# A change to a kernel

A Trainium2 kernel in Tile for eight cores. Each change is traced through the code before it is run; then its result is given, and at the end why.

## The inputs

From the reference program:

~~~python
D_MODEL = 1024
BATCH = 1
SEQ = 512
DEPTH = 2
D_MIX = D_MODEL
A_WIDTH = D_MIX // 2
B_WIDTH = D_MIX - A_WIDTH
A_HEADS = 4
A_HEAD_DIM = A_WIDTH // A_HEADS
CHUNK = 128
B_HEADS = 4
B_VAL_DIM = B_WIDTH // B_HEADS
B_KEY_DIM = B_VAL_DIM // 2
QK_WIDTH = B_HEADS * B_KEY_DIM
GATE_RANK = 16
GATE_NORMALIZER = 16.0
N_IN = 2 * A_WIDTH + 2 * QK_WIDTH + 2 * B_WIDTH + 2 * GATE_RANK
D_FF = 2816
CONV_WIDTH = 3
EPS = 1e-6
kernel_name = "hybrid_gmlp_gla_convffn_encoder"
_drawn_inputs = setup_float32
def setup_float32(seed: int = 0) -> dict:
    key = jax.random.key(0)
    ks = jax.random.split(key, 20)
    f32 = jnp.float32
    nrm = lambda k, shape, scale: jax.random.normal(k, shape, f32) * scale
    return {
        "x": nrm(ks[0], (BATCH, SEQ, D_MODEL), 1.0),
        "g_mix": 1.0 + nrm(ks[1], (DEPTH, D_MODEL), 0.02),
        "w_in": nrm(ks[2], (DEPTH, D_MODEL, N_IN), D_MODEL ** -0.5),
        "w_s": nrm(ks[3], (DEPTH, A_HEADS, CHUNK, CHUNK), CHUNK ** -0.5),
        "b_s": 1.0 + nrm(ks[4], (DEPTH, A_HEADS, CHUNK), 0.1),
        "ln_g": 1.0 + nrm(ks[5], (DEPTH, A_HEADS, A_HEAD_DIM), 0.02),
        "ln_b": nrm(ks[6], (DEPTH, A_HEADS, A_HEAD_DIM), 0.02),
        "w_gate_f": nrm(ks[7], (DEPTH, GATE_RANK, QK_WIDTH), GATE_RANK ** -0.5),
        "b_gate_f": nrm(ks[8], (DEPTH, QK_WIDTH), 0.1),
        "w_gate_b": nrm(ks[9], (DEPTH, GATE_RANK, QK_WIDTH), GATE_RANK ** -0.5),
        "b_gate_b": nrm(ks[10], (DEPTH, QK_WIDTH), 0.1),
        "g_gla": 1.0 + nrm(ks[11], (DEPTH, B_HEADS, B_VAL_DIM), 0.02),
        "w_out": nrm(ks[12], (DEPTH, D_MIX, D_MODEL), D_MIX ** -0.5),
        "g_ffn": 1.0 + nrm(ks[13], (DEPTH, D_MODEL), 0.02),
        "w_up": nrm(ks[14], (DEPTH, D_MODEL, 2 * D_FF), D_MODEL ** -0.5),
        "conv_w": nrm(ks[15], (DEPTH, CONV_WIDTH, 2 * D_FF), CONV_WIDTH ** -0.5),
        "conv_b": nrm(ks[16], (DEPTH, 2 * D_FF), 0.02),
        "w_down": nrm(ks[17], (DEPTH, D_FF, D_MODEL), D_FF ** -0.5),
        "g_final": 1.0 + nrm(ks[18], (D_MODEL,), 0.02),
    }
def setup_float32(seed=0):
    import zlib
    import numpy as np
    out = dict(_drawn_inputs(seed))
    spreads = {}
    factors = {'ln_g': 4.7,
     'ln_b': 4.745,
     'b_gate_f': 3.6,
     'b_gate_b': 3.343,
     'g_gla': 5.315,
     'g_ffn': 2.988,
     'conv_b': 3.093,
     'g_final': 2.906}
    for name, (base, spread) in spreads.items():
        noise = np.random.default_rng([zlib.crc32(name.encode()), seed]).standard_normal(out[name].shape)
        drawn = base * np.exp(spread * noise) if base else spread * noise
        out[name] = __import__('jax').numpy.asarray(drawn.astype(out[name].dtype))
    for name, factor in factors.items():
        out[name] = (out[name] * factor).astype(out[name].dtype)
    return out
def setup_inputs():
    return {k: jnp.asarray(v).astype(jnp.bfloat16) for k, v in setup_float32(0).items()}
~~~

## The kernel

This version passes the check below. Parts that the changes do not touch are left out, as marked.

~~~python
import ml_dtypes
import numpy as np
import concourse.bass as bass
from concourse import mybir
S = 512
HW_TILES = ((0, 128), (128, 128), (256, 96))
D_FF = 2816
EPS = 1e-6
ALL8 = ("core_a", "core_b", "hbm")
HEAD = ("core_a", "core_b")
LNEXP = "natural_log_exp_and_others"
GELU = "gelu_and_others"
def input_shard_spec():
    return {
        "x": (None, None, ALL8),
        "g_mix": (None, ALL8),
        "g_ffn": (None, ALL8),
        "g_final": (ALL8,),
        "w_out": (None, None, ALL8),
        "w_down": (None, None, ALL8),
        "w_s": (None, HEAD, None, None),
        "b_s": (None, HEAD, None),
# ... lines 23 to 31 left out
    bf = ml_dtypes.bfloat16
# ... lines 33 to 52 left out
def kernel(tc, ins, outs):
    nc = tc.nc
    bf = mybir.dt.bfloat16
    f32 = mybir.dt.float32
    i32 = mybir.dt.int32
    A = mybir.ActivationFunctionType
    O = mybir.AluOpType
    out = outs[0]
    PE, ACT, DVE, POOL, SP = nc.tensor, nc.scalar, nc.vector, nc.gpsimd, nc.sync
# ... lines 62 to 76 left out
    with es:
# ... lines 78 to 80 left out
        wk1 = es.enter_context(tc.sbuf_pool(name="wk1", bufs=1))
        psp = es.enter_context(tc.psum_pool(name="psp", bufs=8))
        def ps(name, dt=f32):
            if dt == f32:
                return psp.tile([128, 512], f32, name=name, tag="ps")
            return psp.tile([128, 1024], dt, name=name, tag="ps")
        E = mybir.EngineType
# ... lines 88 to 91 left out
        wz = cst.tile([128, 512], bf, name="wz")
        DVE.memset(wz[:], 0.0)
        def warm(n):
            p = ps("warm")
            for _ in range(n):
                PE.matmul(p[:], wz[:, 0:128], wz[:], start=True, stop=True)
        warm(6)
        xin = cst.tile([128, 4, 128], bf, name="xin")
        SP.dma_start(out=xin[:], in_=ins["x"][0].rearrange("(n p) c -> p n c", p=128))
        vga = cst.tile([2, 128], bf, name="vga")
        ACT.dma_start(out=vga[:], in_=ins["g_mix"][:, :])
        ident = cst.tile([128, 128], bf, name="ident")
        SP.dma_start(out=ident[:], in_=ident_d[:, :])
        wkr, wq2, wv, wva, wu, wg = [], [], [], [], [], []
        wgate, wo, wupg, wupv, wdn = [], [], [], [], []
        for l in range(2):
            wkr.append(big.tile([128, 8, 96], bf, name=f"wkr{l}"))
            wq2.append(big.tile([128, 8, 128], bf, name=f"wq2{l}"))
            wva.append(big.tile([128, 8, 128], bf, name=f"wva{l}"))
            wv.append(big.tile([128, 8, 128], bf, name=f"wv{l}"))
            wu.append(big.tile([128, 8, 128], bf, name=f"wu{l}"))
            wg.append(big.tile([128, 8, 128], bf, name=f"wg{l}"))
            wo.append(big.tile([128, 2, 4, 128], bf, name=f"wo{l}"))
            wupg.append(big.tile([128, 8, 352], bf, name=f"wupg{l}"))
            wupv.append(big.tile([128, 8, 352], bf, name=f"wupv{l}"))
            wdn.append(big.tile([128, 3, 8, 128], bf, name=f"wdn{l}"))
            t = big.tile([128, 128], bf, name=f"wgate{l}")
            wgate.append(t)
        rT = cst.tile([128, 4, 132], bf, name="rT")
        reset = cst.tile([128, 2, 130], bf, name="reset")
        win = [ins["w_in"][l].rearrange("(k p) c -> p k c", p=128) for l in range(2)]
        def after(ap, src):
            if src is not None:
                POOL.tensor_copy(ap, src)
        def load_gate(l, eng):
            eng.dma_start(out=wgate[l][64:80, 0:64], in_=ins["w_gate_f"][l])
            eng.dma_start(out=wgate[l][80:96, 64:128], in_=ins["w_gate_b"][l])
            eng.dma_start(out=wgate[l][97:98, 0:64], in_=ins["b_gate_f"][l][None, :])
            eng.dma_start(out=wgate[l][97:98, 64:128], in_=ins["b_gate_b"][l][None, :])
        def load_kr(l, src=None):
            after(wkr[l][0:1, 0, 0:1], src)
            SP.dma_start(out=wkr[l][:, :, 64:96], in_=win[l][:, :, 2560:2592])
            SP.dma_start(out=wkr[l][:, :, 0:64], in_=win[l][:, :, bass.ds(head_sp * 64 + 1280, 64)])
        def load_seg(t, l, off, src=None):
            after(t[0:1, 0, 0:1], src)
            SP.dma_start(out=t[:], in_=win[l][:, :, bass.ds(head_sp * 128 + off, 128)])
        def load_u(l, src=None):
            load_seg(wu[l], l, 0, src)
        def load_va(l, src=None):
            load_seg(wva[l], l, 512, src)
        def load_q(l, src=None):
            after(wq2[l][0:1, 0, 0:1], src)
            SP.dma_start(out=wq2[l][:, :, 0:64], in_=win[l][:, :, bass.ds(head_sp * 64 + 1024, 64)])
        def load_v(l, src=None):
            load_seg(wv[l], l, 1536, src)
        def load_g(l, src=None):
            load_seg(wg[l], l, 2048, src)
        def load_wo(l, src=None):
            after(wo[l][0:1, 0, 0, 0:1], src)
            SP.dma_start(
                out=wo[l][:], in_=ins["w_out"][l].rearrange("(a h p) c -> p a h c", a=2, h=4)
            )
        def load_up(l, src=None):
            w = ins["w_up"][l].rearrange("(k p) c -> p k c", p=128)
            after(wupg[l][0:1, 0, 0:1], src)
            SP.dma_start(out=wupg[l][:], in_=w[:, :, bass.ds(pid_sp * 352, 352)])
            SP.dma_start(out=wupv[l][:], in_=w[:, :, bass.ds(pid_sp * 352 + D_FF, 352)])
        def load_dn(l, src=None):
            d = ins["w_down"][l].rearrange("(r q) c -> q r c", r=8)
            after(wdn[l][0:1, 0, 0, 0:1], src)
            for j, (o, n) in enumerate(HW_TILES):
                SP.dma_start(out=wdn[l][0:n, j], in_=d[o : o + n])
        load_kr(0)
        load_q(0)
        ones = cst.tile([128, 128], bf, name="ones")
        DVE.memset(ones[:], 1.0)
        ones_e = cst.tile([128, 128], bf, name="ones_e")
        DVE.memset(ones_e[:], 1.0 / 128)
        eps = cst.tile([128, 1], f32, name="eps")
        DVE.memset(eps[:], EPS)
        c8 = cst.tile([8, 128], bf, name="c8")
        DVE.memset(c8[:], 1.0 / 1024)
        sgn = cst.tile([128, 2], f32, name="sgn")
# ... lines 175 to 178 left out
        xg_all = [big.tile([128, 2, 8, 256], bf, name=f"xgall{i}") for i in range(2)] * 2
        ss_all = [big.tile([8, 2, 256], bf, name=f"ssall{i}") for i in range(4)]
        mix_all = [big.tile([128, 8, 2, 256], bf, name=f"mixall{l}") for l in range(2)]
        hid_all = [big.tile([128, 8, 512], bf, name=f"hid_{j}") for j in range(2)] + [
            big.tile([128, 2, 8, 256], bf, name="hid_2")
        ]
        fin_all = xg_all[0][:].rearrange("p a r f -> p (a r f)").rearrange("p (n r c) -> p n r c", n=4, r=8)
        fss_all = big.tile([128, 2, 8, 2], f32, name="fss_all")
# ... lines 187 to 189 left out
        NSEM = 4 * 4 + 2 * 2 + 2 * 4 + 4
        cc = es.enter_context(
            tc.collective(replica_groups=[list(range(8))], shared_outs=shared, sems=NSEM)
        )
        for t in wgate:
            POOL.memset(t[64:128, :], 0.0)
            POOL.memset(t[96:97, :], 30000.0)
        POOL.memset(rT[64:96, :, 0:2], 0.0)
        POOL.memset(rT[64:96, :, 130:132], 0.0)
        POOL.memset(rT[96:98], 1.0)
        POOL.memset(rT[96:97, :, 2:130], 0.0)
        POOL.memset(reset[:], 1.0)
        POOL.memset(reset[:, :, 0:1], 0.0)
        load_gate(0, ACT)
        sem_i = [0]
        def bcast(dst, src, pattern, acquire):
            sem = cc.sems[sem_i[0]]
            sem_i[0] += 1
            inc = cc.remote_dma_broadcast_einops(dst, src, repeat=pattern, remote_sem=sem)
            cc.wait_inc(sem, inc, acquire=[acquire])
        def rsqrt(dst, src, tmp):
            ACT.activation(tmp, src, A.Ln, bias=eps[0 : src.shape[0], :])
            ACT.activation(dst, tmp, A.Exp, scale=-0.5)
        def send_x(i, add):
            ssrs = []
            sqs = []
            for hf in range(2):
                xg = wk.tile([128, 256], bf, name="xg")
                x_new = add(hf, xg)
                bcast(xg_all[i][:, hf], xg[:], "R p f -> S p R f", xg_all[i][:, hf])
                sq = wk.tile([128, 256], bf, name="sq")
                ACT.activation(sq[:], x_new[:], A.Square)
                sqs.append(sq)
            warm(2)
            for hf in range(2):
                pss = ps("pss")
                PE.matmul(pss[0:1, 0:256], ones[:, 0:1], sqs[hf][:], start=True, stop=True)
                ssr = wk.tile([1, 256], bf, name="ssr")
                DVE.tensor_copy(ssr[:], pss[0:1, 0:256])
                bcast(ss_all[i][:, hf], ssr[:], "R p f -> S (R p) f", ss_all[i][:, hf])
                warm(1 if hf == 0 else 3)
            return xg
        def add_into(xT, pxs, g):
            xTg = [wk1.tile([128, 256], f32, name=f"xTg{hf}") for hf in range(2)]
            xn = [wk.tile([128, 256], f32, name=f"xT{hf}") for hf in range(2)]
            for hf in range(2):
                POOL.tensor_scalar(xTg[hf][:], xT[hf][:], g, None, O.mult)
            def add(hf, xg):
                DVE.scalar_tensor_tensor(xg[:], pxs[hf][:, 0:256], g, xTg[hf][:], O.mult, O.add)
                DVE.tensor_tensor(xn[hf][:], pxs[hf][:, 0:256], xT[hf][:], O.add)
                return xn[hf]
            return xn, add
        def recv_rstd(i, hf, rstd):
            prs = ps("prs")
            PE.matmul(prs[:, 0:256], c8[:], ss_all[i][:, hf], start=True, stop=True)
            rln = wk.tile([128, 256], f32, name="rln")
            rsqrt(rstd[:, hf], prs[:, 0:256], rln[:])
# ... lines 247 to 251 left out
        cga = cst.tile([128, 2], f32, name="cga")
        DVE.tensor_copy(cga[:], pga[:, 0:2])
        xT = [wk.tile([128, 256], f32, name=f"xT{hf}") for hf in range(2)]
        def first(hf, xg):
            src = px0[:, hf * 256 : hf * 256 + 256]
            DVE.tensor_scalar(xg[:], src, cga[:, 0:1], None, O.mult)
            DVE.tensor_copy(xT[hf][:], src)
            return xT[hf]
        mark = send_x(0, first)
        mk = mark[0:1, 0:1]
        load_g(0, mk)
        load_u(0)
        load_va(0)
        load_v(0)
        masks = cst.tile([128, 4, 128], bf, name="masks")
        SP.dma_start(out=masks[:], in_=masks_d[:, :].rearrange("p (a i) -> p a i", a=4))
        tab = cst.tile([128, 5, 6], f32, name="tab")
# ... lines 269 to 272 left out
        ws_raw = cst.tile([128, 2, 128], bf, name="ws_raw")
        SP.dma_start(out=ws_raw[:], in_=ins["w_s"][:, 0].rearrange("l i j -> i l j"))
        bs_row = cst.tile([1, 2, 128], bf, name="bs_row")
        SP.dma_start(out=bs_row[:], in_=ins["b_s"][:, 0, :].unsqueeze(0))
        lng = cst.tile([128, 2, 128], bf, name="lng")
        SP.dma_start(out=lng[:], in_=ins["ln_g"][:, 0, :].unsqueeze(0).broadcast_to([128, 2, 128]))
        lnb = cst.tile([128, 2, 128], bf, name="lnb")
        SP.dma_start(out=lnb[:], in_=ins["ln_b"][:, 0, :].unsqueeze(0).broadcast_to([128, 2, 128]))
        vec = cst.tile([5, 128], bf, name="vec")
# ... lines 282 to 285 left out
        cw = cst.tile([8, 2, 352], bf, name="cw")
# ... lines 287 to 297 left out
        wsT = cst.tile([128, 2, 128], bf, name="wsT")
        cwT = cst.tile([128, 2, 3, 8], f32, name="cwT")
        col = cst.tile([128, 5], f32, name="col")
        ghalf = cst.tile([128, 2], f32, name="ghalf")
        def setup_ws():
            p = ps("vecT", bf)
            PE.transpose(p[:, 0:5], vec[:], ident[0:5, 0:5])
            for l in range(2):
                PE.transpose(p[:, 128 + l * 128 : 256 + l * 128], ws_raw[:, l, :], ident[:])
            DVE.tensor_copy(col[:], p[:, 0:5])
            DVE.tensor_scalar(ghalf[:], col[:, 2:4], 0.5, None, O.mult)
            DVE.tensor_copy(wsT[:], p[:, 128:384].rearrange("p (l i) -> p l i", l=2))
        cgh = cst.tile([128, 3, 2], f32, name="cgh")
        def setup_cw():
            p = ps("cwT", bf)
            for gv in range(2):
                for j, (o, n) in enumerate(HW_TILES):
                    PE.transpose(
                        p[0:n, (gv * 3 + j) * 8 : (gv * 3 + j) * 8 + 8], cw[:, gv, o : o + n], ident[0:8, 0:8]
                    )
            for gv in range(2):
                for lo, hi, n in ((0, 2, 128), (2, 3, 96)):
                    DVE.tensor_scalar(
                        cwT[0:n, gv, lo:hi, :],
                        p[0:n, (gv * 3 + lo) * 8 : (gv * 3 + hi) * 8].rearrange("p (j c) -> p j c", c=8),
                        0.5 if gv else 1.0,
                        None,
                        O.mult,
                    )
            for lo, hi, n in ((0, 2, 128), (2, 3, 96)):
                DVE.tensor_scalar(cgh[0:n, lo:hi, :], cwT[0:n, 0, lo:hi, 3:8:4], 0.5, None, O.mult)
        def gate_diag(l):
            t = wk1.tile([128, 3, 3, 128], bf, name="dg")
            for j, (o, n) in enumerate(HW_TILES):
                DVE.tensor_tensor(
                    t[0:n, j],
                    ident[0:n, :].unsqueeze(1).broadcast_to([n, 3, 128]),
                    cwT[0:n, 0, j, 4 * l : 4 * l + 3].unsqueeze(2).broadcast_to([n, 3, 128]),
                    O.mult,
                )
            return t
        for l in range(2):
            xa = xg_all[2 * l]
            pkr = ps("p_kr")
            rstd = wk1.tile([128, 2, 256], bf, name="rstd")
            rln2 = wk1.tile([128, 512], f32, name="rln2")
            for hf in range(2):
# ... lines 345 to 350 left out
                        stop=k == 7,
                    )
                if hf == 0:
                    warm(2)
                    prs = ps("prs")
                    PE.matmul(
                        prs[:], c8[:], ss_all[2 * l][:].rearrange("p a f -> p (a f)"), start=True, stop=True
                    )
                    rsqrt(rstd[:].rearrange("p a f -> p (a f)"), prs[:], rln2[:])
            hT = [big.tile([128, 8, 256], bf, name=f"hT{hf}", tag=f"h{hf}") for hf in range(2)]
            def scale_h(eng, hf, off):
                for r in range(0, 8, 4):
                    eng.tensor_tensor(
                        hT[hf][:, r : r + 4, :],
                        xa[:, bass.ds(off, 1), r : r + 4, :].rearrange("p o r f -> p (o r) f"),
                        rstd[:, bass.ds(off, 1), :].broadcast_to([128, 4, 256]),
                        O.mult,
                    )
            def proj(p, w, m, hf):
                for k in range(8):
                    PE.matmul(
                        p[0:m, hf * 256 : hf * 256 + 256], w[:, k, :], hT[hf][:, k, :], start=k == 0, stop=k == 7
                    )
            DVE.tensor_copy(wq2[l][:, :, 64:128], wq2[l][:, :, 0:64])
            la = wk1.tile([128, 4, 130], f32, name="la")
            ab = wk1.tile([128, 4, 130], f32, name="ab")
            pre = wk1.tile([128, 4, 130], f32, name="pre")
            em = wk1.tile([128, 4, 128], f32, name="em")
            ep = wk1.tile([128, 2, 128], f32, name="ep")
            kb = wk1.tile([64, 512], bf, name="kb")
            pu = ps("p_u")
            u = wk1.tile([128, 256], bf, name="u")
            va = wk1.tile([128, 2, 128], f32, name="va")
            th = wk1.tile([128, 256], f32, name="th")
            vb = wk1.tile([128, 4, 128], bf, name="vb")
            kinv = wk1.tile([128, 4, 128], bf, name="kinv")
            qdec = wk1.tile([128, 2, 128], bf, name="qdec")
            qc = wk1.tile([128, 2, 3, 128], bf, name="qc")
            def kr(dst, lo, n, off):
                DVE.tensor_tensor(
                    dst,
                    pkr[lo : lo + n].rearrange("p (a n i) -> p a n i", a=2, n=2)[:, bass.ds(off, 1)].rearrange(
                        "p o n i -> p (o n) i"
                    ),
                    rstd[lo : lo + n]
                    .rearrange("p a (n i) -> p a n i", n=2)[:, bass.ds(off, 1)]
                    .rearrange("p o n i -> p (o n) i"),
                    O.mult,
                )
            pzs = [None, None]
            def gate_z(c):
                pzs[c] = ps("p_z")
                z = pzs[c][:, 0:260].rearrange("p (n i) -> p n i", n=2)
                PE.matmul(z[0:64], wgate[l][64:98, 0:64], rT[64:98, 2 * c : 2 * c + 2, 1:131], start=True, stop=True)
                PE.matmul(z[64:128], wgate[l][64:98, 64:128], rT[64:98, 2 * c : 2 * c + 2, 0:130], start=True, stop=True)
                a = ab[:, 2 * c : 2 * c + 2, :]
                ACT.activation(a, z, A.Abs)
                ACT.activation(a, a, A.Exp, scale=-1.0)
                ACT.activation(a, a, A.Ln, bias=1.0)
                DVE.scalar_tensor_tensor(la[:, 2 * c : 2 * c + 2, :], z, 0.0, a, O.min, O.subtract)
                DVE.tensor_tensor_scan(
                    pre[:, 2 * c : 2 * c + 2, :].rearrange("p n i -> p (n i)"),
                    reset[:].rearrange("p n i -> p (n i)"),
                    la[:, 2 * c : 2 * c + 2, :].rearrange("p n i -> p (n i)"),
                    0.0,
                    O.mult,
                    O.add,
                )
            pva, pq, pv, pk, pg = ps("p_va"), ps("p_q"), ps("p_v"), ps("p_k"), ps("p_g")
            def raw(p, w):
                for k in range(8):
                    PE.matmul(
                        p[:, 0:256],
                        w[:, k, :],
                        xa[:, bass.ds(half_t, 1), k, :].rearrange("p o f -> p (o f)"),
                        start=k == 0,
                        stop=k == 7,
                    )
            def values(half):
                for n in range(2 * half, 2 * half + 2):
                    for k in range(8):
                        PE.matmul(
                            pv[:, n * 128 : (n + 1) * 128],
                            hT[half][:, k, (n % 2) * 128 : (n % 2) * 128 + 128],
                            wv[l][:, k, :],
                            start=k == 0,
                            stop=k == 7,
                        )
            raw(pq, wq2[l])
            kr(rT[64:96, 0:2, 2:130], 64, 32, half_v)
            kr(rT[64:96, 2:4, 2:130], 64, 32, oth_v)
            scale_h(DVE, 0, half_v)
            scale_h(POOL, 1, oth_p)
            for c, off in ((0, half_v), (1, oth_v)):
                kr(kb[:, c * 256 : c * 256 + 256].rearrange("p (n i) -> p n i", n=2), 0, 64, off)
            gate_z(0)
            gate_z(1)
            raw(pg, wg[l])
            proj(pu, wu[l], 128, 0)
            for n in range(2):
                for k in range(8):
                    PE.matmul(
                        pva[:, n * 128 : (n + 1) * 128],
                        hT[0][:, k, n * 128 : n * 128 + 128],
                        wva[l][:, k, :],
                        start=k == 0,
                        stop=k == 7,
                    )
            for d in range(2):
                PE.matmul(pk[d * 64 : d * 64 + 64, :], ident[0:64, 0:64], kb[:], start=True, stop=True)
            values(0)
            values(1)
            ACT.activation(ep[:], pre[:, 0:2, 1:129], A.Exp, scale=sgn[:, 0:1])
            epr = wk1.tile([128, 2, 128], f32, name="epr")
            POOL.tensor_tensor(
# ... lines 466 to 470 left out
            for c in range(2):
                ACT.activation(
                    em[:, 2 * c : 2 * c + 2], pre[:, 2 * c : 2 * c + 2, 1:129], A.Exp, scale=sgn[:, 1:2]
                )
            def inv(c):
                DVE.tensor_tensor(
                    kinv[:, 2 * c : 2 * c + 2],
                    pk[:, c * 256 : c * 256 + 256].rearrange("p (n i) -> p n i", n=2),
                    em[:, 2 * c : 2 * c + 2],
                    O.mult,
                )
            ct = wk1.tile([128, 6, 4], f32, name="ct")
            DVE.tensor_tensor(
                ct[:],
                tab[:, 0:4, :].rearrange("p t k -> p k t"),
                pre[:, :, 129:130].rearrange("p n o -> p o n").broadcast_to([128, 6, 4]),
                O.mult,
            )
            inv(0)
            cx = wk1.tile([128, 6], f32, name="cx")
            DVE.tensor_reduce(cx[:], ct[:], mybir.AxisListType.X, O.add)
            ce = wk1.tile([128, 6], f32, name="ce")
            ACT.activation(ce[:], cx[:], A.Exp, scale=1.0 / 16)
            ACT.activation(vb[:, 0:2], pv[:, 0:256].rearrange("p (n e) -> p n e", n=2), A.Copy)
            ACT.preload_act_table_set(GELU)
            inv(1)
            DVE.scalar_tensor_tensor(
                qdec[:], pq[:, 0:256].rearrange("p (n i) -> p n i", n=2), 0.125, epr[:], O.mult, O.mult
            )
            cm = wk1.tile([128, 6], f32, name="cm")
# ... lines 501 to 508 left out
            pgs = wk1.tile([128, 256], f32, name="pgs")
            DVE.tensor_tensor(
                pgs[:], pg[:, 0:256], rstd[:, bass.ds(half_v, 1), :].rearrange("p o f -> p (o f)"), O.mult
            )
            pt = ps("p_kt", bf)
            for n in range(4):
                PE.transpose(pt[:, n * 128 : (n + 1) * 128], kinv[:, n, :], ident[:])
            kt = wk1.tile([128, 4, 128], bf, name="kt")
            DVE.tensor_copy(vb[:, 2:4], pv[:, 256:512].rearrange("p (n e) -> p n e", n=2))
            DVE.tensor_copy(kt[:], pt[:, 0:512].rearrange("p (n e) -> p n e", n=4))
            pscs = []
            for d in range(2):
                psc = ps("p_s")
                for c in range(2):
                    PE.matmul(
                        psc[:, c * 128 : (c + 1) * 128],
                        kinv[d * 64 : d * 64 + 64, c, :],
                        qdec[d * 64 : d * 64 + 64, c, :],
                        start=True,
                        stop=True,
                    )
                pscs.append(psc)
            pd = ps("p_d")
            for n in range(4):
                PE.matmul(pd[:, n * 128 : (n + 1) * 128], kt[:, n, :], vb[:, n, :], start=True, stop=True)
            ds = wk1.tile([128, 4, 128], bf, name="ds")
            ACT.activation(va[:], pva[:, 0:256].rearrange("p (n e) -> p n e", n=2), A.Gelu)
            ACT.activation(ds[:], pd[:].rearrange("p (n e) -> p n e", n=4), A.Copy)
            ACT.activation(th[:], pgs[:], A.Tanh, scale=0.5)
            ACT.activation(u[:], pu[:, 0:256], A.Gelu)
            ACT.preload_act_table_set(LNEXP)
            if l == 0:
                setup_ws()
            st = wk1.tile([128, 2, 6], f32, name="st")
            mv = wk1.tile([128, 2, 2], f32, name="mv")
            var = wk1.tile([128, 2], f32, name="var")
            rs = wk1.tile([128, 2], f32, name="rs")
            nt = wk1.tile([128, 2], f32, name="nt")
            sc = wk1.tile([128, 4, 128], bf, name="sc")
            sg = wk1.tile([128, 256], f32, name="sg")
            vc = wk1.tile([128, 2, 128], f32, name="vc")
            vh = wk1.tile([128, 2, 128], bf, name="vh")
            def mask(d):
                DVE.tensor_tensor(
                    sc[:, 2 * d : 2 * d + 2, :],
                    pscs[d][:, 0:256].rearrange("p (a i) -> p a i", a=2),
                    masks[:, 2 * d : 2 * d + 2, :],
                    O.mult,
                )
            def center(n):
                DVE.scalar_tensor_tensor(
                    vc[:, n, :], va[:, n, :], mv[:, n, 0:1], lng[:, l, :], O.subtract, O.mult
                )
            mask(0)
            for n in range(2):
                DVE.bn_stats(st[:, n, :], va[:, n, :])
            for n in range(2):
                DVE.bn_aggr(mv[:, n, :], st[:, n, :])
            mask(1)
            DVE.tensor_scalar(var[:], mv[:, :, 1], EPS, None, O.add)
            center(0)
            DVE.tensor_scalar(rs[:].bitcast(i32), var[:].bitcast(i32), 1, None, O.arith_shift_right)
            center(1)
            DVE.tensor_scalar(
                rs[:].bitcast(i32), rs[:].bitcast(i32), -1.0, float(0x5F3759DF), O.mult, O.add
            )
            for _ in range(2):
                DVE.tensor_tensor(nt[:], rs[:], rs[:], O.mult)
                DVE.scalar_tensor_tensor(nt[:], nt[:], -0.5, var[:], O.mult, O.mult)
                DVE.scalar_tensor_tensor(rs[:], nt[:], 1.5, rs[:], O.add, O.mult)
            for n in range(2):
                DVE.scalar_tensor_tensor(
                    vh[:, n, :], vc[:, n, :], rs[:, n : n + 1], lnb[:, l, :], O.mult, O.add
                )
            DVE.scalar_tensor_tensor(sg[:], th[:], 1.0, pgs[:], O.add, O.mult)
            po = ps("p_o")
            for c in range(2):
                o_ = po[:, c * 128 : (c + 1) * 128]
                others = [m for m in range(4) if m != c]
                PE.matmul(o_, vb[:, c, :], sc[:, c, :], start=True, stop=False)
                PE.matmul(o_, vb[:, c, :], sc[:, 2 + c, :], start=False, stop=False)
                for x, m in enumerate(others):
                    PE.matmul(o_, ds[:, m, :], qc[:, c, x, :], start=False, stop=x == 2)
            so = wk1.tile([128, 256], bf, name="so")
            ACT.activation(so[:], po[:, 0:256], A.Square)
            pm = ps("p_m")
            for n in range(2):
                o_ = pm[:, n * 128 : (n + 1) * 128]
                PE.matmul(o_, ones[0:1, :], bs_row[:, l, :], start=True, stop=False)
                PE.matmul(o_, vh[:, n, :], wsT[:, l, :], start=False, stop=True)
            pn = ps("p_n")
            PE.matmul(pn[:, 0:256], ones_e[:], so[:], start=True, stop=True)
            mxa = wk1.tile([128, 256], bf, name="mxa")
            mxb = wk1.tile([128, 256], bf, name="mxb")
            DVE.tensor_tensor(mxa[:], pm[:, 0:256], u[:], O.mult)
            bcast(mix_all[l][:, :, 0, :], mxa[:], "R p f -> S p R f", mix_all[l][:, :, 0, :])
            ro = wk1.tile([128, 256], f32, name="ro")
            rsqrt(ro[:], pn[:, 0:256], ro[:])
            DVE.scalar_tensor_tensor(sg[:], po[:, 0:256], ghalf[:, l : l + 1], sg[:], O.mult, O.mult)
            DVE.tensor_tensor(mxb[:], ro[:], sg[:], O.mult)
            bcast(mix_all[l][:, :, 1, :], mxb[:], "R p f -> S p R f", mix_all[l][:, :, 1, :])
            if l == 0:
                setup_cw()
            dg = gate_diag(l)
            warm(6)
            pxs = [ps("p_x0"), ps("p_x1")]
            for ab_ in range(2):
                if ab_:
                    warm(2)
                for s in range(2):
                    for h in range(4):
                        PE.matmul(
                            pxs[s][:, 0:256],
                            wo[l][:, ab_, h, :],
                            mix_all[l][:, 2 * h + s, ab_, :],
                            start=ab_ == 0 and h == 0,
                            stop=ab_ == 1 and h == 3,
                        )
            xT, add = add_into(xT, pxs, col[:, l : l + 1])
            mark = send_x(2 * l + 1, add)
            if l == 0:
                load_dn(0, mark[0:1, 0:1])
# ... lines 631 to 634 left out
            rstd = wk1.tile([128, 2, 256], bf, name="rstd")
            pz0 = [ps("p_upg"), ps("p_upv")]
            def up0(hf, gv):
                for k in range(8):
                    PE.matmul(
                        pz0[gv][:, hf * 256 : hf * 256 + 256],
                        (wupg, wupv)[gv][l][:, k, 0:128],
                        xf[:, hf, k, :],
                        start=k == 0,
                        stop=k == 7,
                    )
# ... lines 646 to 650 left out
            rln2 = wk1.tile([128, 512], f32, name="rln2")
# ... lines 652 to 656 left out
            h2 = [big.tile([128, 8, 256], bf, name=f"h2{hf}", tag=f"h{hf}") for hf in range(2)]
            def scale_h2(eng, hf, r):
                eng.tensor_tensor(
                    h2[hf][:, r : r + 4, :],
                    xf[:, hf, r : r + 4, :],
                    rstd[:, hf : hf + 1, :].broadcast_to([128, 4, 256]),
                    O.mult,
                )
# ... lines 665 to 668 left out
            zr = wk1.tile([128, 512], f32, name="zr")
            DVE.tensor_tensor(zr[:], pz0[1][:], rstd_f, O.mult)
            zg0 = wk.tile([128, 512], bf, name="zg")
            DVE.tensor_tensor(zg0[:], pz0[0][:], rstd_f, O.mult)
            scale_h2(DVE, 1, 0)
            def up(j, pz, order):
                o, n = HW_TILES[j]
                for gv, hf in order:
                    for k in range(8):
                        PE.matmul(
                            pz[gv][0:n, hf * 256 : hf * 256 + 256],
                            (wupg, wupv)[gv][l][:, k, o : o + n],
                            h2[hf][:, k, :],
                            start=k == 0,
                            stop=k == 7,
                        )
            def val(j, src, a, b, z1):
                n = HW_TILES[j][1]
                c_ = cwT[0:n, 1, j, 4 * l : 4 * l + 4]
                ACT.activation(z1[0:n, a:b], src[0:n, a:b], A.Identity, scale=c_[:, 1:2], bias=c_[:, 3:4])
                lo, hi = max(a, 1), min(b, 511)
                DVE.scalar_tensor_tensor(
                    z1[0:n, lo:b], src[0:n, lo - 1 : b - 1], c_[:, 0:1], z1[0:n, lo:b], O.mult, O.add
                )
                DVE.scalar_tensor_tensor(
                    z1[0:n, a:hi], src[0:n, a + 1 : hi + 1], c_[:, 2:3], z1[0:n, a:hi], O.mult, O.add
                )
            def gate_conv(j, zg, pc, a, b):
                n = HW_TILES[j][1]
                lo, hi = max(a, 1), min(b, 511)
                PE.matmul(pc[0:n, a:b], dg[0:n, j, 1, 0:n], zg[0:n, a:b], start=True, stop=False)
                PE.matmul(pc[0:n, lo:b], dg[0:n, j, 0, 0:n], zg[0:n, lo - 1 : b - 1], start=False, stop=False)
                PE.matmul(pc[0:n, a:hi], dg[0:n, j, 2, 0:n], zg[0:n, a + 1 : hi + 1], start=False, stop=True)
            def act(j, pc, z1, a, b):
                n = HW_TILES[j][1]
                th2 = wk.tile([128, 512], f32, name="th2")
                ACT.activation(
                    th2[0:n, a:b], pc[0:n, a:b], A.Tanh, scale=0.5, bias=cgh[0:n, j, l : l + 1]
                )
                DVE.scalar_tensor_tensor(
                    z1[0:n, a:b], pc[0:n, a:b], cwT[0:n, 0, j, 4 * l + 3 : 4 * l + 4], z1[0:n, a:b], O.add, O.mult
                )
                hid = wk.tile([128, 512], bf, name=f"hid{a}")
                DVE.scalar_tensor_tensor(hid[0:n, a:b], th2[0:n, a:b], 1.0, z1[0:n, a:b], O.add, O.mult)
                dst = hid_all[2][0:n, a // 256] if j == 2 else hid_all[j][0:n]
                bcast(dst, hid[0:n, a:b], "R p f -> S p R f", dst)
                return hid
            def new_z():
                return wk.tile([128, 512], f32, name="z1")
            def copy_g(j, pz):
                n = HW_TILES[j][1]
                zg = wk.tile([128, 512], bf, name="zg")
                ACT.activation(zg[0:n], pz[0][0:n], A.Copy)
                return zg
            pz1 = [ps("p_upg"), ps("p_upv")]
            up(1, pz1, ((1, 0), (0, 0)))
            z1 = new_z()
            val(0, zr, 0, 512, z1)
            pc = ps("p_c")
            gate_conv(0, zg0, pc, 0, 512)
            act(0, pc, z1, 0, 512)
            up(1, pz1, ((1, 1), (0, 1)))
            z1 = new_z()
            val(1, pz1[1], 0, 512, z1)
            zg1 = copy_g(1, pz1)
            pz2 = [ps("p_upg"), ps("p_upv")]
            up(2, pz2, ((1, 0), (1, 1)))
            pc = ps("p_c")
            gate_conv(1, zg1, pc, 0, 512)
            up(2, pz2, ((0, 0), (0, 1)))
            act(1, pc, z1, 0, 512)
            z1 = new_z()
            val(2, pz2[1], 0, 512, z1)
            zg2 = copy_g(2, pz2)
            pcs = [ps("p_c"), ps("p_c")]
            for a in (0, 256):
                gate_conv(2, zg2, pcs[a // 256], a, a + 256)
            for a in (0, 256):
                hid = act(2, pcs[a // 256], z1, a, a + 256)
            if l == 0:
                load_q(1, hid[0:1, 511:512])
                load_va(1)
            ACT.preload_act_table_set(LNEXP)
            pfs = [ps("p_f0"), ps("p_f1")]
            for j, (o, n) in enumerate(HW_TILES):
                for hf in range(2):
                    for r in range(8):
                        rhs = hid_all[2][0:n, hf, r, :] if j == 2 else hid_all[j][0:n, r, hf * 256 : hf * 256 + 256]
                        PE.matmul(
                            pfs[hf][:, 0:256],
# ... lines 759 to 762 left out
                        )
            xT, add = add_into(xT, pfs, cga[:, 1:2] if l == 0 else col[:, 4:5])
            if l == 0:
                mark = send_x(2, add)
                load_v(1, mark[0:1, 0:1])
                load_g(1)
                load_wo(1)
                load_up(1)
                load_dn(1)
        sqs = []
        fin = [wk.tile([128, 2, 128], bf, name="fin") for hf in range(2)]
        fss = [wk.tile([128, 2], f32, name="fss") for hf in range(2)]
        for hf in range(2):
            xg = wk.tile([128, 256], bf, name="xg")
            x_new = add(hf, xg)
            sq = wk.tile([128, 256], bf, name="sq")
# ... lines 779 to 790 left out
        for hf in range(2):
            tot = wk.tile([128, 2], f32, name="tot")
            DVE.tensor_reduce(tot[:], fss_all[:, hf].rearrange("p r n -> p n r"), mybir.AxisListType.X, O.add)
            fr = wk.tile([128, 2], f32, name="fr")
# ... lines 795 to 803 left out
~~~

## The check

Each version is built for the chip and then run in the instruction-level simulator with its race detector on. The run must end, and the outputs must be finite and agree with the reference within bounds. A version can fail by a data race, a semaphore race, a deadlock, NaN or inf, wrong values, a read of memory that it has not written, or a refusal by the build. The simulator fills memory that was never written with NaN and refuses most reads of bytes that still belong to an earlier tile. Tile gives a tile its slot at its first write; tiles of one tag take their slots in the order in which the code first writes them, while other ready work may be reordered; a deadlock over slots is found when the kernel is built.

## Change 1, to the kernel above

~~~diff
--- before.py
+++ after.py
@@ -162,7 +162,6 @@
             for j, (o, n) in enumerate(HW_TILES):
                 SP.dma_start(out=wdn[l][0:n, j], in_=d[o : o + n])
         load_kr(0)
-        load_q(0)
         ones = cst.tile([128, 128], bf, name="ones")
         DVE.memset(ones[:], 1.0)
         ones_e = cst.tile([128, 128], bf, name="ones_e")
@@ -227,7 +226,7 @@
                 ssr = wk.tile([1, 256], bf, name="ssr")
                 DVE.tensor_copy(ssr[:], pss[0:1, 0:256])
                 bcast(ss_all[i][:, hf], ssr[:], "R p f -> S (R p) f", ss_all[i][:, hf])
-                warm(1 if hf == 0 else 3)
+                warm(1 if hf == 0 else (3 if i == 0 else 1))
             return xg
         def add_into(xT, pxs, g):
             xTg = [wk1.tile([128, 256], f32, name=f"xTg{hf}") for hf in range(2)]
@@ -259,7 +258,8 @@
             return xT[hf]
         mark = send_x(0, first)
         mk = mark[0:1, 0:1]
-        load_g(0, mk)
+        load_q(0, mk)
+        load_g(0)
         load_u(0)
         load_va(0)
         load_v(0)
@@ -327,10 +327,10 @@
             for lo, hi, n in ((0, 2, 128), (2, 3, 96)):
                 DVE.tensor_scalar(cgh[0:n, lo:hi, :], cwT[0:n, 0, lo:hi, 3:8:4], 0.5, None, O.mult)
         def gate_diag(l):
-            t = wk1.tile([128, 3, 3, 128], bf, name="dg")
-            for j, (o, n) in enumerate(HW_TILES):
+            t = wk1.tile([128, 2, 3, 128], bf, name="dg")
+            for i, j, n in ((0, 0, 128), (1, 2, 96)):
                 DVE.tensor_tensor(
-                    t[0:n, j],
+                    t[0:n, i],
                     ident[0:n, :].unsqueeze(1).broadcast_to([n, 3, 128]),
                     cwT[0:n, 0, j, 4 * l : 4 * l + 3].unsqueeze(2).broadcast_to([n, 3, 128]),
                     O.mult,
@@ -351,7 +351,8 @@
                         stop=k == 7,
                     )
                 if hf == 0:
-                    warm(2)
+                    if l == 0:
+                        warm(2)
                     prs = ps("prs")
                     PE.matmul(
                         prs[:], c8[:], ss_all[2 * l][:].rearrange("p a f -> p (a f)"), start=True, stop=True
@@ -372,8 +373,8 @@
                         p[0:m, hf * 256 : hf * 256 + 256], w[:, k, :], hT[hf][:, k, :], start=k == 0, stop=k == 7
                     )
             DVE.tensor_copy(wq2[l][:, :, 64:128], wq2[l][:, :, 0:64])
-            la = wk1.tile([128, 4, 130], f32, name="la")
-            ab = wk1.tile([128, 4, 130], f32, name="ab")
+            la = [wk1.tile([128, 2, 130], f32, name=f"la{c}") for c in range(2)]
+            ab = [wk1.tile([128, 2, 130], f32, name=f"ab{c}") for c in range(2)]
             pre = wk1.tile([128, 4, 130], f32, name="pre")
             em = wk1.tile([128, 4, 128], f32, name="em")
             ep = wk1.tile([128, 2, 128], f32, name="ep")
@@ -398,25 +399,33 @@
                     O.mult,
                 )
             pzs = [None, None]
-            def gate_z(c):
-                pzs[c] = ps("p_z")
-                z = pzs[c][:, 0:260].rearrange("p (n i) -> p n i", n=2)
-                PE.matmul(z[0:64], wgate[l][64:98, 0:64], rT[64:98, 2 * c : 2 * c + 2, 1:131], start=True, stop=True)
-                PE.matmul(z[64:128], wgate[l][64:98, 64:128], rT[64:98, 2 * c : 2 * c + 2, 0:130], start=True, stop=True)
-                a = ab[:, 2 * c : 2 * c + 2, :]
-                ACT.activation(a, z, A.Abs)
-                ACT.activation(a, a, A.Exp, scale=-1.0)
-                ACT.activation(a, a, A.Ln, bias=1.0)
-                DVE.scalar_tensor_tensor(la[:, 2 * c : 2 * c + 2, :], z, 0.0, a, O.min, O.subtract)
-                DVE.tensor_tensor_scan(
-                    pre[:, 2 * c : 2 * c + 2, :].rearrange("p n i -> p (n i)"),
-                    reset[:].rearrange("p n i -> p (n i)"),
-                    la[:, 2 * c : 2 * c + 2, :].rearrange("p n i -> p (n i)"),
-                    0.0,
-                    O.mult,
-                    O.add,
-                )
-            pva, pq, pv, pk, pg = ps("p_va"), ps("p_q"), ps("p_v"), ps("p_k"), ps("p_g")
+            def gate_z():
+                two = range(2)
+                zs = []
+                for c in two:
+                    z = ps("p_z")[:, 0:260].rearrange("p (n i) -> p n i", n=2)
+                    PE.matmul(z[0:64], wgate[l][64:98, 0:64], rT[64:98, 2 * c : 2 * c + 2, 1:131], start=True, stop=True)
+                    PE.matmul(z[64:128], wgate[l][64:98, 64:128], rT[64:98, 2 * c : 2 * c + 2, 0:130], start=True, stop=True)
+                    zs.append(z)
+                for c in two:
+                    ACT.activation(ab[c][:], zs[c], A.Abs)
+                for c in two:
+                    ACT.activation(ab[c][:], ab[c][:], A.Exp, scale=-1.0)
+                for c in two:
+                    ACT.activation(ab[c][:], ab[c][:], A.Ln, bias=1.0)
+                for c in two:
+                    DVE.scalar_tensor_tensor(la[c][:], zs[c], 0.0, ab[c][:], O.min, O.subtract)
+                for c in two:
+                    DVE.tensor_tensor_scan(
+                        pre[:, 2 * c : 2 * c + 2, :].rearrange("p n i -> p (n i)"),
+                        reset[:].rearrange("p n i -> p (n i)"),
+                        la[c][:].rearrange("p n i -> p (n i)"),
+                        0.0,
+                        O.mult,
+                        O.add,
+                    )
+            pva, pq, pk, pg = ps("p_va"), ps("p_q"), ps("p_k"), ps("p_g")
+            pv = []
             def raw(p, w):
                 for k in range(8):
                     PE.matmul(
@@ -427,11 +436,12 @@
                         stop=k == 7,
                     )
             def values(half):
-                for n in range(2 * half, 2 * half + 2):
+                pv.append(ps("p_v"))
+                for n in range(2):
                     for k in range(8):
                         PE.matmul(
-                            pv[:, n * 128 : (n + 1) * 128],
-                            hT[half][:, k, (n % 2) * 128 : (n % 2) * 128 + 128],
+                            pv[half][:, n * 128 : (n + 1) * 128],
+                            hT[half][:, k, n * 128 : (n + 1) * 128],
                             wv[l][:, k, :],
                             start=k == 0,
                             stop=k == 7,
@@ -443,8 +453,7 @@
             scale_h(POOL, 1, oth_p)
             for c, off in ((0, half_v), (1, oth_v)):
                 kr(kb[:, c * 256 : c * 256 + 256].rearrange("p (n i) -> p n i", n=2), 0, 64, off)
-            gate_z(0)
-            gate_z(1)
+            gate_z()
             raw(pg, wg[l])
             proj(pu, wu[l], 128, 0)
             for n in range(2):
@@ -491,7 +500,7 @@
             DVE.tensor_reduce(cx[:], ct[:], mybir.AxisListType.X, O.add)
             ce = wk1.tile([128, 6], f32, name="ce")
             ACT.activation(ce[:], cx[:], A.Exp, scale=1.0 / 16)
-            ACT.activation(vb[:, 0:2], pv[:, 0:256].rearrange("p (n e) -> p n e", n=2), A.Copy)
+            ACT.activation(vb[:, 0:2], pv[0][:, 0:256].rearrange("p (n e) -> p n e", n=2), A.Copy)
             ACT.preload_act_table_set(GELU)
             inv(1)
             DVE.scalar_tensor_tensor(
@@ -514,7 +523,6 @@
             for n in range(4):
                 PE.transpose(pt[:, n * 128 : (n + 1) * 128], kinv[:, n, :], ident[:])
             kt = wk1.tile([128, 4, 128], bf, name="kt")
-            DVE.tensor_copy(vb[:, 2:4], pv[:, 256:512].rearrange("p (n e) -> p n e", n=2))
             DVE.tensor_copy(kt[:], pt[:, 0:512].rearrange("p (n e) -> p n e", n=4))
             pscs = []
             for d in range(2):
@@ -528,6 +536,7 @@
                         stop=True,
                     )
                 pscs.append(psc)
+            ACT.activation(vb[:, 2:4], pv[1][:, 0:256].rearrange("p (n e) -> p n e", n=2), A.Copy)
             pd = ps("p_d")
             for n in range(4):
                 PE.matmul(pd[:, n * 128 : (n + 1) * 128], kt[:, n, :], vb[:, n, :], start=True, stop=True)
@@ -537,8 +546,6 @@
             ACT.activation(th[:], pgs[:], A.Tanh, scale=0.5)
             ACT.activation(u[:], pu[:, 0:256], A.Gelu)
             ACT.preload_act_table_set(LNEXP)
-            if l == 0:
-                setup_ws()
             st = wk1.tile([128, 2, 6], f32, name="st")
             mv = wk1.tile([128, 2, 2], f32, name="mv")
             var = wk1.tile([128, 2], f32, name="var")
@@ -560,11 +567,11 @@
                     vc[:, n, :], va[:, n, :], mv[:, n, 0:1], lng[:, l, :], O.subtract, O.mult
                 )
             mask(0)
+            mask(1)
             for n in range(2):
                 DVE.bn_stats(st[:, n, :], va[:, n, :])
             for n in range(2):
                 DVE.bn_aggr(mv[:, n, :], st[:, n, :])
-            mask(1)
             DVE.tensor_scalar(var[:], mv[:, :, 1], EPS, None, O.add)
             center(0)
             DVE.tensor_scalar(rs[:].bitcast(i32), var[:].bitcast(i32), 1, None, O.arith_shift_right)
@@ -591,13 +598,15 @@
                     PE.matmul(o_, ds[:, m, :], qc[:, c, x, :], start=False, stop=x == 2)
             so = wk1.tile([128, 256], bf, name="so")
             ACT.activation(so[:], po[:, 0:256], A.Square)
+            if l == 0:
+                setup_ws()
+            pn = ps("p_n")
+            PE.matmul(pn[:, 0:256], ones_e[:], so[:], start=True, stop=True)
             pm = ps("p_m")
             for n in range(2):
                 o_ = pm[:, n * 128 : (n + 1) * 128]
                 PE.matmul(o_, ones[0:1, :], bs_row[:, l, :], start=True, stop=False)
                 PE.matmul(o_, vh[:, n, :], wsT[:, l, :], start=False, stop=True)
-            pn = ps("p_n")
-            PE.matmul(pn[:, 0:256], ones_e[:], so[:], start=True, stop=True)
             mxa = wk1.tile([128, 256], bf, name="mxa")
             mxb = wk1.tile([128, 256], bf, name="mxb")
             DVE.tensor_tensor(mxa[:], pm[:, 0:256], u[:], O.mult)
@@ -613,8 +622,6 @@
             warm(6)
             pxs = [ps("p_x0"), ps("p_x1")]
             for ab_ in range(2):
-                if ab_:
-                    warm(2)
                 for s in range(2):
                     for h in range(4):
                         PE.matmul(
@@ -696,18 +703,29 @@
             def gate_conv(j, zg, pc, a, b):
                 n = HW_TILES[j][1]
                 lo, hi = max(a, 1), min(b, 511)
-                PE.matmul(pc[0:n, a:b], dg[0:n, j, 1, 0:n], zg[0:n, a:b], start=True, stop=False)
-                PE.matmul(pc[0:n, lo:b], dg[0:n, j, 0, 0:n], zg[0:n, lo - 1 : b - 1], start=False, stop=False)
-                PE.matmul(pc[0:n, a:hi], dg[0:n, j, 2, 0:n], zg[0:n, a + 1 : hi + 1], start=False, stop=True)
+                PE.matmul(pc[0:n, a:b], dg[0:n, j // 2, 1, 0:n], zg[0:n, a:b], start=True, stop=False)
+                PE.matmul(pc[0:n, lo:b], dg[0:n, j // 2, 0, 0:n], zg[0:n, lo - 1 : b - 1], start=False, stop=False)
+                PE.matmul(pc[0:n, a:hi], dg[0:n, j // 2, 2, 0:n], zg[0:n, a + 1 : hi + 1], start=False, stop=True)
+            def gate_taps(j, src):
+                c_ = cwT[:, 0, j, 4 * l : 4 * l + 4]
+                zc = wk1.tile([128, 512], f32, name="zc")
+                ACT.activation(zc[:], src[:], A.Identity, scale=c_[:, 1:2], bias=c_[:, 3:4])
+                DVE.scalar_tensor_tensor(zc[:, 1:512], src[:, 0:511], c_[:, 0:1], zc[:, 1:512], O.mult, O.add)
+                DVE.scalar_tensor_tensor(zc[:, 0:511], src[:, 1:512], c_[:, 2:3], zc[:, 0:511], O.mult, O.add)
+                return zc
             def act(j, pc, z1, a, b):
                 n = HW_TILES[j][1]
                 th2 = wk.tile([128, 512], f32, name="th2")
-                ACT.activation(
-                    th2[0:n, a:b], pc[0:n, a:b], A.Tanh, scale=0.5, bias=cgh[0:n, j, l : l + 1]
-                )
-                DVE.scalar_tensor_tensor(
-                    z1[0:n, a:b], pc[0:n, a:b], cwT[0:n, 0, j, 4 * l + 3 : 4 * l + 4], z1[0:n, a:b], O.add, O.mult
-                )
+                if j == 1:
+                    ACT.activation(th2[:], pc[:], A.Tanh, scale=0.5)
+                    DVE.tensor_tensor(z1[:], pc[:], z1[:], O.mult)
+                else:
+                    ACT.activation(
+                        th2[0:n, a:b], pc[0:n, a:b], A.Tanh, scale=0.5, bias=cgh[0:n, j, l : l + 1]
+                    )
+                    DVE.scalar_tensor_tensor(
+                        z1[0:n, a:b], pc[0:n, a:b], cwT[0:n, 0, j, 4 * l + 3 : 4 * l + 4], z1[0:n, a:b], O.add, O.mult
+                    )
                 hid = wk.tile([128, 512], bf, name=f"hid{a}")
                 DVE.scalar_tensor_tensor(hid[0:n, a:b], th2[0:n, a:b], 1.0, z1[0:n, a:b], O.add, O.mult)
                 dst = hid_all[2][0:n, a // 256] if j == 2 else hid_all[j][0:n]
@@ -730,11 +748,9 @@
             up(1, pz1, ((1, 1), (0, 1)))
             z1 = new_z()
             val(1, pz1[1], 0, 512, z1)
-            zg1 = copy_g(1, pz1)
             pz2 = [ps("p_upg"), ps("p_upv")]
             up(2, pz2, ((1, 0), (1, 1)))
-            pc = ps("p_c")
-            gate_conv(1, zg1, pc, 0, 512)
+            pc = gate_taps(1, pz1[0])
             up(2, pz2, ((0, 0), (0, 1)))
             act(1, pc, z1, 0, 512)
             z1 = new_z()
~~~

### Trace

1. Hunks in order.
 - `load_q(0)` leaves the early loads and becomes `load_q(0, mk)` before `load_g(0)`. It touches `wq2[0]`, `wg[0]` and the POOL and SP queues.
 - `warm(...)` counts shrink. One call becomes layer 0 only, and one in the `ab_` loop goes. These touch tag `ps`.
 - `gate_diag` builds `[128, 2, 3, 128]` for tiles 0 and 2.
 - `la`, `ab` become lists of two tiles in `wk1`.
 - `gate_z` handles both chunks in phases.
 - `pv` becomes a list of two `ps` tiles.
 - The copy into `vb[:, 2:4]` moves from DVE to ACT, after the `psc` matmuls.
 - `setup_ws()` moves after `so`; `mask(1)` moves up; `pn` comes before `pm`.
 - `gate_taps` replaces the PE gate convolution for j=1; `act` branches on j; `zg1` and one `pc` go.

2. Does `wq2[0]` still arrive before its readers? `after(wq2[l][0:1, 0, 0:1], src)` copies one bf16 element from `mark`, a `[128, 256]` bf16 tile, so the shapes are [1,1]. The DMA then overwrites `[:, :, 0:64]`, that element included: a tracked write after write. `DVE.tensor_copy(wq2[l][:, :, 64:128], wq2[l][:, :, 0:64])` comes later in layer 0 and fills the other half before `raw(pq, wq2[l])`. `load_g(0)` with `src=None` only omits its copy; its DMA writes all of `wg[0]`. The copy reads `xg` as the old one did, and `mark` comes from `send_x(0, first)`, which needs no `wq2`. No cycle forms.

3. Warm calls write only their own `ps` tile and nothing reads it. In layer 1 with i=1 or 2, `warm(1)` still makes a first write. Two calls removed mean fewer tiles in the ring.

4. `gate_diag` indices: (i, j, n) = (0,0,128) and (1,2,96). Reads use `dg[0:n, j // 2, ...]`: j=0 gives 0, j=2 gives 1 with n=96. Is `gate_conv` ever called with j=1, which would read slot 0? The remaining calls are `gate_conv(0, zg0, ...)` and `gate_conv(2, zg2, ...)`; the `gate_conv(1, ...)` line is deleted. Rows 96 to 127 of slot 1 stay unwritten, and `0:n` never reaches them.

5. `gate_z`, c=0: z is 260 fp32 columns, 1040 bytes, one bank. The two matmuls write partitions 0–63 and 64–127; the quadrants differ, and the zero regions named by the Trainium skill (PSUM) are bank × quadrants, so neither clears the other. c=1 uses another `ps` tile and `rT[..., 2:4, ...]`. ACT Abs writes `ab[c]`, Exp and Ln work in place, `la[c]` takes min and subtract, and the scan writes `pre[:, 2c:2c+2]`. Shapes agree: [128,2,130], flattened to 260, with `reset` 260. Chunk c reads only `ab[c]` and `la[c]`, each fully written first. `pzs` is left as `[None, None]` with no printed reader. Lines 466–470 and 501–508 are left out; whether they name `la` or `ab` cannot be told.

6. Could the extra `ps` tile deadlock at eight slots? First writes in layer 0 run: `pkr`, warm, `prs`, `pq`, z0, z1, `pg`, `pu`: eight. `pva` and `pk` take the slots of warm and `prs`, free after the warm matmuls and after the Ln in `rsqrt`. `pv[0]` needs a third release: `pkr`, free once the `kb` calls of `kr` end; these need only `pkr` and `rstd`, and stand earlier. `pv[1]` takes z0's slot, freed by `DVE.scalar_tensor_tensor(la[c][:], zs[c], ...)`, which needs ACT work on z and no later PE work. Live then: `pq`, z1, `pg`, `pu`, `pva`, `pk`, `pv[0]`, `pv[1]`. `pt` takes z1, freed likewise.

7. Continuing: `psc` d=0 and d=1 need two slots, and `pd` a third. `pk` is freed by `inv(0)`, `inv(1)`; `pq` by `qdec`; `pg` by `pgs`; `pv[0]` by the ACT copy. All precede `pt` in the code and none needs `psc`. So three slots are available even though `pv[1]` is held until its moved copy. Layer 1 lacks the warm tile, which leaves one slot more. The slots progress.

8. `values(0)` appends index 0 and `values(1)` index 1. Half 1 uses `hT[1][:, k, 0:128]` and `128:256`, the old `(n % 2) * 128`. The two column groups in a bank each finish (k=7) before the next starts, so clearing bits harms nothing already summed.

9. The moved copy: `ACT.activation(vb[:, 2:4], pv[1][:, 0:256]..., A.Copy)` writes bf16 to SBUF, legal for ACT, and stands before `pd` reads `vb[:, n, :]` for n=2,3. It follows `preload_act_table_set(GELU)`; the Trainium skill (ScalarE activation LUTs) says copy is filler in every set. Values keep order: chunks 2 and 3.

10. `setup_ws` now follows `so`. It writes `col`, `ghalf`, `wsT`. First printed readers: `pm` reads `wsT`, `sg` reads `ghalf`, `add_into` reads `col`; all are later. `vecT` takes a `ps` slot while `po` is live, with `psc`, `pd`, `pva` released by mask, `ds` and Gelu ops already coded. `pn` needs `so`, which needs `po` only; `pm` needs `vh`. The swap adds no circular wait.

11. `mask(1)` earlier on DVE reads `pscs[1]` and `masks`, both written; `sc` halves are disjoint.

12. `gate_taps(1, pz1[0])`: is `pz1[0]` complete? `up(1, ...)` covers (0,0) and (0,1) beforehand, so all 512 columns are written with n=128. ACT fills all of `zc`; then DVE adds `src[:, 0:511]` into `1:512` and `src[:, 1:512]` into `0:511`. Each has one PSUM tensor input and one SBUF, legal by the one-PSUM-input rule. The tap indices 0, 1, 2 and edges match `gate_conv` with lo=1, hi=511.

13. Is the bias counted twice? `zc` already holds `c_[:, 3:4]`. `act` for j=1 uses `Tanh, scale=0.5` without bias: 0.5·(conv+b), equal to the old form with `cgh` = 0.5·b. Then z1 = zc·z1, equal to the old (pc+b)·z1. Gate taps have factor 1.0 and value taps 0.5, as set in `setup_cw`. `hid` is unchanged, and the source is now fp32 rather than bf16, so accuracy does not fall.

14. `pc` is now an SBUF tile at j=1; `pc[:]` is valid, and the DVE product has two SBUF inputs starting at partition 0. FFN slots: `pz0`, `pz1`, `pc`, `pz2` make at most seven; `pcs` follow as `pz1` is freed by `val`, `gate_taps`, before `act(1)`. `zc` in `wk1` is rewritten only in layer 1, after `act(1)` of layer 0 is tracked. Space: `zc` adds 2048 bytes, `dg` gives back 768; growth from these two is 1280 bytes and the total cannot be formed.

15. Broadcasts: each `act` still issues one and each `send_x` four, so the semaphore count is unchanged, and payload dependencies for reusing `xg_all` and `hid_all` stay as they were.

16. Weighing: no fault found. The riskiest new access is `pv[1]`'s slot; it is closed by the `la[c]` line that frees z0 with no later PE work. The next is the j=1 bias, closed by `Tanh, scale=0.5` without bias. The forecast is a pass, with the left-out lines the remaining doubt.

Verdict before the run: it passes the check (chance of passing: 88 in 100).

### Result

The version passed the check.

## Why change 1 passed

A near version read memory that it had not written, or went out of bounds:

~~~text
concourse.bass_interp.WorkerFailure: Worker process crashed during simulation: 1 (exit code 1), 2 (exit code 1), 3 (exit code 1), 4 (exit code 1), 5 (exit code 1), 6 (exit code 1), 7 (exit code 1), 8 (exit code 1)
Worker 1 raised RuntimeError: Attempt to read data for sbuf tensor vb_327 (id: 88) accessed memory that's uninitialized
(The other workers' errors are in this exception's `raised`, and on stderr.)
~~~

From that version to this one:

~~~diff
--- before.py
+++ after.py
@@ -537,9 +537,9 @@
                     )
                 pscs.append(psc)
+            ACT.activation(vb[:, 2:4], pv[1][:, 0:256].rearrange("p (n e) -> p n e", n=2), A.Copy)
             pd = ps("p_d")
             for n in range(4):
                 PE.matmul(pd[:, n * 128 : (n + 1) * 128], kt[:, n, :], vb[:, n, :], start=True, stop=True)
             ds = wk1.tile([128, 4, 128], bf, name="ds")
-            ACT.activation(vb[:, 2:4], pv[1][:, 0:256].rearrange("p (n e) -> p n e", n=2), A.Copy)
             ACT.activation(va[:], pva[:, 0:256].rearrange("p (n e) -> p n e", n=2), A.Gelu)
             ACT.activation(ds[:], pd[:].rearrange("p (n e) -> p n e", n=4), A.Copy)
~~~

The place most easily broken is the second half of `vb`. The change deletes the DVE copy into `vb[:, 2:4]` that stood before `pd`, so a new write must stand before the loop `PE.matmul(pd[:, n * 128 : (n + 1) * 128], kt[:, n, :], vb[:, n, :], ...)`, which reads `vb[:, 2]` and `vb[:, 3]`. The line that keeps it right is `ACT.activation(vb[:, 2:4], pv[1][:, 0:256]..., A.Copy)`, issued ahead of `pd`.

Tile derives dependencies from the accesses in the order the code writes them. A read written before its only producer gets no edge to it; the later write merely waits for the read.

The near version held the same ACT line after the `pd` loop. Its run stopped with a read of "sbuf tensor vb_327" that is "uninitialized". The two versions differ only in the position of that line, so the read is likely the `pd` matmul at n = 2; the message names the tile but not the instruction. `vb[:, 0:2]` was written earlier from `pv[0]` in both versions.

The rest held as well: `gate_taps` carries the bias `c_[:, 3:4]` once, and `act` for j == 1 adds none. The rule comes from the code and the message.

On a chip. No chip run of this version is shown, and a pass in the simulator leaves that open.

The trace in hindsight. The forecast was right. Step 9 decided it: the moved copy "stands before `pd` reads `vb[:, n, :]` for n=2,3", which is exactly what the near version lacks. Step 16 ranked the slot of `pv[1]` as riskiest and did not return to `vb`, but the needed line was already closed. Step 3 is false in "Two calls removed mean fewer tiles in the ring": the `warm(2)` under `if hf == 0:` stays for l == 0, so layer 0 loses one such tile and layer 1 loses two. Step 3 also misplaces "In layer 1 with i=1 or 2": `send_x(2 * l + 1, add)` gives i=1 and `send_x(2, add)` stands under `if l == 0:`, so both run in layer 0, and layer 1 calls it with i=3; the `warm(1)` there still writes its tile. The result settles the slot doubt of steps 6, 7 and 14, since the build ended. Steps 5 and 14 left lines not printed and a space total that cannot be formed; the pass settles both for this build.

To carry over. When a copy that fills part of a tile moves to another engine or place, check that it still stands in the code before the first read of that part, since under Tile a read written earlier gets no dependency on it.
